# A change to a kernel

A Trainium2 kernel in raw Bass. Each change is traced through the code before it is run; then its result is given, and at the end why.

## The inputs

From the reference program:

~~~python
D_MODEL = 1024
BATCH = 1
SEQ = 512
DEPTH = 1
DEC_BATCH = 8
DEC_SEQ = 1
PAST_LEN = 2048
PAGE_SIZE = 128
H_A = 4
DK_A = 128
DV_A = 128
W_QK_A = H_A * DK_A
W_V_A = H_A * DV_A
C_CONV = 2 * W_QK_A + W_V_A
CONV_W = 4
CHUNK = 64
H_B = 8
HD_B = 64
W_B = H_B * HD_B
MOBA_BLOCK = 256
MOBA_TOPK = 3
Q_BLOCK = 64
ROPE_THETA = 500000.0
ROT_DIM = HD_B // 4
D_FF = 4 * D_MODEL
EPS = 1e-6
SPLIT_SIZES = (C_CONV, W_V_A, H_A, H_A, W_B, W_B, W_B, D_MODEL, D_MODEL)
N_IN = C_CONV + W_V_A + 2 * H_A + 3 * W_B + 2 * D_MODEL
F32 = jnp.float32
kernel_name = 'hybrid_gated_delta_moba_step'
_drawn_inputs = setup_inputs
def setup_inputs(seed: int = 0) -> dict:
    key = jax.random.key(seed)
    keys = jax.random.split(key, 20)
    n_pages = PAST_LEN // PAGE_SIZE
    n_pool = (DEC_BATCH * n_pages * 5) // 4
    def normal(k, shape, scale):
        return jax.random.normal(k, shape, F32) * scale
    def gain(k, shape):
        return 1.0 + normal(k, shape, 0.02)
    perm = jax.random.permutation(keys[4], n_pool)
    page_table = perm[:DEC_BATCH * n_pages].reshape(DEC_BATCH, n_pages).astype(jnp.int32)
    dt = jnp.exp(jax.random.uniform(keys[9], (DEPTH, H_A), F32, math.log(1e-3), math.log(1e-1)))
    return {
        'x_prompt': normal(keys[0], (BATCH, SEQ, D_MODEL), 1.0),
        'x_sample': normal(keys[1], (DEC_BATCH, DEC_SEQ, D_MODEL), 1.0),
        'cache_k': normal(keys[2], (DEPTH, n_pool, PAGE_SIZE, H_B, HD_B), 1.0),
        'cache_v': normal(keys[3], (DEPTH, n_pool, PAGE_SIZE, H_B, HD_B), 1.0),
        'page_table': page_table,
        'state_delta': normal(keys[5], (DEPTH, DEC_BATCH, H_A, DK_A, DV_A), 0.05),
        'state_conv': normal(keys[6], (DEPTH, DEC_BATCH, CONV_W - 1, C_CONV), 1.0),
        'norm1_w': gain(keys[7], (DEPTH, D_MODEL)),
        'w_in': normal(keys[8], (DEPTH, D_MODEL, N_IN), D_MODEL ** -0.5),
        'conv_w': normal(keys[10], (DEPTH, CONV_W, C_CONV), CONV_W ** -0.5),
        'a_log': jnp.log(jax.random.uniform(keys[11], (DEPTH, H_A), F32, 1.0, 16.0)),
        'dt_bias': dt + jnp.log(-jnp.expm1(-dt)),
        'delta_norm_w': gain(keys[12], (DEPTH, DV_A)),
        'w_proj_a': normal(keys[13], (DEPTH, W_V_A, D_MODEL), W_V_A ** -0.5),
        'w_proj_b': normal(keys[14], (DEPTH, W_B, D_MODEL), W_B ** -0.5),
        'w_out': normal(keys[15], (DEPTH, D_MODEL, D_MODEL), D_MODEL ** -0.5),
        'norm2_w': gain(keys[16], (DEPTH, D_MODEL)),
        'w_up': normal(keys[17], (DEPTH, D_MODEL, D_FF), D_MODEL ** -0.5),
        'w_down': normal(keys[18], (DEPTH, D_FF, D_MODEL), D_FF ** -0.5),
        'norm_f_w': gain(keys[19], (D_MODEL,)),
    }
def setup_inputs(seed=0):
    import zlib
    import numpy as np
    out = dict(_drawn_inputs(seed))
    spreads = {}
    factors = {'delta_norm_w': 65.478,
     'norm2_w': 9.353,
     'norm_f_w': 23.397,
     'cache_k': 4.447,
     'cache_v': 4.073}
    for name, (base, spread) in spreads.items():
        noise = np.random.default_rng([zlib.crc32(name.encode()), seed]).standard_normal(out[name].shape)
        drawn = base * np.exp(spread * noise) if base else spread * noise
        out[name] = jnp.asarray(drawn.astype(out[name].dtype))
    for name, factor in factors.items():
        out[name] = (out[name] * factor).astype(out[name].dtype)
    return out
~~~

## The kernel

This version passes the check below. Parts that the changes do not touch are left out, as marked.

~~~python
from contextlib import ExitStack
import numpy as np
import concourse.bass as bass
from concourse import mybir
ALU = mybir.AluOpType
ACT = mybir.ActivationFunctionType
AX = mybir.AxisListType
F32 = mybir.dt.float32
F32R = mybir.dt.float32r
I32 = mybir.dt.int32
U8 = mybir.dt.uint8
P = 128
DM = 1024
SEQ = 512
NS = 8
NT = SEQ + NS
KT = DM // P
# ... lines 18 to 21 left out
CC = 3 * HA * DA
CW = 4
HB, DB = 8, 64
WB = HB * DB
NBLK = 8
TOPK = 3
ROT = DB // 4
HALF = ROT // 2
DFF = 4 * DM
EPS = 1e-6
# ... lines 32 to 38 stand in the diff
Q_SCALE = DA ** -0.5
C_Z, C_BA, C_Q, C_K, C_V, C_GA, C_GB = 1536, 2048, 2056, 2568, 3080, 3592, 4616
# ... lines 41 to 43 left out
N1 = len(UNITS1)
U_GATE = N1
U_MERGE = U_GATE + 16
# ... lines 47 to 70 left out
    return order
GROUPS = NS * NPAGE // 2
# ... lines 73 to 79 stand in the diff
def constants():
    i = np.arange(P)
# ... lines 82 to 103 left out
class Link:
    def __init__(self, eng, sem):
        self.eng, self.sem, self.n = eng, sem, 0
    def __call__(self, ins):
        self.n = self.n + 1
        ins.then_inc(self.sem, 1)
        self.eng.wait_ge(self.sem, self.n)
def hybrid_step(nc, const_f, const_m, x_prompt, x_sample, cache_k, cache_v, page_table, state_delta, state_conv,
# ... lines 112 to 119 left out
    with ExitStack() as ctx:
        pos = [16512]
        def at(name, shape, dt=F32, offset=None):
            size = int(np.prod(shape[1:])) * (1 if dt == U8 else 4)
            if offset is None:
                offset = pos[0]
                pos[0] += (size + 31) // 32 * 32
            return nc.alloc_sbuf_tensor_at(name, shape, dt, offset=offset)
# ... lines 128 to 130 left out
        w_low = at("w_low", [P, 2, KT, P], F32R)
        sq_ = at("sqb", [P, 2, HA, DA], F32, split_at)
        vb1 = at("vb1", [P, WB], F32, split_at + 12800)
        xh = at("xh", [P, KT, NT], F32R)
        xl = at("xl", [P, KT, NT], F32R)
        hw = at("hw", [P, KT, NT], F32, split_at + 16384)
        yy = at("yy", [P, 4, DM], F32, split_at + 16384 + 16640)
        ht_at = pos[0]
        ht = at("ht", [P, KT, NT])
        gate_a = at("gate_a", [P, 8, NT], F32, ht_at)
        prob = at("prob", [P, 2, 512], F32, ht_at)
# ... lines 142 to 148 stand in the diff
        pt = at("pt", [1, P], I32)
        alog = at("alog", [P, HA])
# ... lines 151 to 163 left out
        tail = at("tail", [P, 12, 3 + NS])
# ... lines 165 to 186 left out
        onb_h = at("onb_h", [P, 4, NT], F32R)
        onb_l = at("onb_l", [P, 4, NT], F32R)
# ... lines 189 to 207 left out
        tm = at("tm", [P, NCH, CC], F32, r1 + 28672)
# ... lines 209 to 212 left out
        zs = at("zs", [P, 4, NT], F32, r1 + 53248)
        mts = at("mts", [NS, 3 * WB], F32, r1 + 53248)
        mq = at("mq", [P, 2, NT], F32, r1 + 77952)
# ... lines 216 to 242 left out
        ps = ctx.enter_context(nc.psum_tensor("ps", [P, 8 * 512], F32))
        def bank(b, n=512, rows=P):
            return ps[0:rows, b * 512:b * 512 + n]
        def unit_ps(b):
            return ps[:, b * 1024 + 256:b * 1024 + 256 + NT]
        ident, ones = cf[:, K_ID:K_ID + P], cf[:, K_ONE:K_ONE + P]
# ... lines 249 to 259 left out
        a_own, v_own, g_own = sem("a_own"), sem("v_own"), sem("g_own")
        w_split_hi, w_split_lo, unit_done = sem("w_split_hi"), sem("w_split_lo"), sem("unit_done")
        unit_out = sem("unit_out")
        names = """x_squares eps_set x_roots y_ready y_turned ht_turned ht_out xn_ready xh_out xl_out mq_turned mt_out mts_out vn_out rope_k
            k_prod k_red tap_out conv_out th_out silu_out tm_turned tm_out qk_turned qk_out att_sums att_max att_exp pt_turned
            pt_out att_pv onb_h_out onb_l_out sel_turned pv_done sq_out sq_red gu_ready gb_sums
# ... lines 266 to 270 left out
            hw_out yf_sums yf_root yf_inv ys_out ys_done y_act y_dve v_scaled vb_masked vb_turned vb_out att_norm att_turned""".split()
        S = {n: sem(n) for n in names}
        once = {
# ... lines 274 to 280 stand in the diff
        }
        once_sem = {engine: sem(f"{engine}_steps") for engine in once}
        once_at = {name: (engine, i) for engine, steps in once.items() for i, name in enumerate(steps)}
        once_done = dict.fromkeys(once, 0)
        def did(name):
            engine, i = once_at[name]
            assert once_done[engine] == i, name
            once_done[engine] += 1
            return once_sem[engine], 1
        def done(name):
            engine, i = once_at[name]
            return once_sem[engine], i + 1
# ... lines 293 to 307 left out
        def load_unit(eng, u):
            if u >= 4:
                eng.wait_ge(S_lo, u - 3)
            for half, src in enumerate(w_source(u)):
                eng.dma_start(w_raw[:, u % 4, 4 * half:4 * half + 4, :], src).then_inc(w_landed[u % 4], 16)
        S_hi, S_lo = w_split_hi, w_split_lo
        def split_high(act, u, base=0):
            s = u % 4
            act.wait_ge(w_landed[s], 32 * (u // 4 + 1) + base * 8)
            if not isinstance(base, int) or base + u >= 2:
                act.wait_ge(unit_done, base + (u - 1))
            act.activation(w_high[:, u % 2], w_raw[:, s], ACT.Copy).then_inc(S_hi, 1)
        def split_low(dve, u, base=0):
            dve.wait_ge(S_hi, base + (u + 1))
            dve.tensor_tensor(w_low[:, u % 2], w_raw[:, u % 4], w_high[:, u % 2].bitcast(F32),
                              ALU.subtract).then_inc(S_lo, 1)
        def product(pe, u, out, rhs_h, rhs_l, ks=range(KT), before_k=None, first=0, whole=None):
            n, last = whole or len(ks), None
            for i, k in enumerate(ks):
                if before_k is not None:
                    before_k(i)
                for w, x in ((w_high, rhs_h), (w_high, rhs_l), (w_low, rhs_h)):
                    for a, b in ((0, 256), (256, NT)):
                        last = pe.matmul(out[:, a:b], w[:, u % 2, k, :], x[:, i, a:b],
                                         start=(first + i == 0 and w is w_high and x is rhs_h),
# ... lines 333 to 343 stand in the diff
        def token_half(ap, half):
            return ap[:, 256 * half:256 * half + 256]
# ... lines 346 to 352 stand in the diff
        @block.sync
        def _(sp):
# ... lines 355 to 435 left out
            with sp.Fori(0, 4) as g:
                for i in range(16):
                    sp.wait_ge(S_lo, g * 16 + (U_MLP + i - 3))
# ... lines 439 to 452 left out
            sp.wait_ge(stored_kv, 16 * 4)
            sp.wait_ge(stored_cs, 16 * 2)
# ... lines 455 to 462 stand in the diff
            def by_head(ap):
                return ap.rearrange("p (h d) -> p h d", h=HA)
            def wide(ap):
                return bc(ap.rearrange("p (h o) -> p h o", o=1), [P, HA, DA])
            for stage, c in delta_order():
                if stage == "turn":
                    q, k, vv = (by_head(tm[:, c, i * 512:(i + 1) * 512]) for i in range(3))
                    if c == 0:
                        g.wait_ge(*done("gate_ready"))
                        g.wait_ge(S["tm_out"], 12)
# ... lines 473 to 485 left out
        def _(act):
# ... lines 487 to 490 left out
            act.dma_start(wr[R_CW:R_CW + 48, :], conv_w[0].rearrange("i (t p) -> (i t) p", p=P)).then_inc(wr_landed, 16)
# ... lines 492 to 506 left out
            for half in range(2):
                act.wait_ge(S["y_turned"], 3 + 2 * half)
                for i, k in enumerate(SPLIT_ORDER):
                    act.wait_ge(S["xl_out"], KT * half + max(i, 1))
                    A(token_half(xh[:, k], half), turned_half(k, half), ACT.Copy,
                      scale=fw[:, R_N1 + k:R_N1 + k + 1]).then_inc(S["xh_out"], 1)
            split_high(act, 1)
            def kept_raw(i):
                t, part = divmod(i, 2)
                n = P if t < 4 else NS
                act.wait_ge(S["ht_turned"], i + 1)
                A(ht[:, 4 * part:4 * part + 4, t * P:t * P + n],
                  bank(7).rearrange("p (k c) -> p k c", k=4)[:, :, 0:n], ACT.Copy).then_inc(S["ht_out"], 1)
            def turned_out(m):
                act.wait_ge(S["mq_turned"], m + 1)
                if m == 8:
                    act.wait_ge(*done("masks_out"))
                src = bank(4 + m % 2).rearrange("p (t c) -> p t c", t=4)
                dst = mtqk[:, :, m * P:(m + 1) * P] if m < 8 else mtv[:, :, (m - 8) * P:(m - 7) * P]
# ... lines 526 to 532 stand in the diff
            def head_out(n):
                act.wait_ge(S["qk_turned"], n + 1)
                A((qt if n < 4 else kt)[:, n % 4], bank(7), ACT.Copy, scale=ATT_SCALE if n < 4 else 1.0)\
                    .then_inc(S["qk_out"], 1)
            for u, (kind, j, _) in enumerate(UNITS1[:U_C]):
                split_high(act, u + 2)
                act.wait_ge(unit_done, u + 1)
                if kind in "qkv":
                    m = m_of[u]
                    if m >= 2:
                        act.wait_ge(S["mq_turned"], m - 1)
                    A(mq[:, m % 2], mix_ps(u), ACT.Copy).then_inc(unit_out, 1)
                    if kind == "v":
                        act.wait_ge(unit_out, u + 1)
                        A(vnew_s[:, j], mq[:, m % 2, SEQ:NT], ACT.Copy).then_inc(S["vn_out"], 1)
                        act.wait_ge(S["vn_out"], j + 1)
                else:
# ... lines 550 to 555 stand in the diff
                if u == 4:
                    act.wait_ge(S["ht_out"], 10)
                    act.dma_start(ht_dram, ht[:]).then_inc(ht_kept, 16)
                if u == 7:
                    act.wait_ge(*done("ba_out"))
                    A(beta[:], ba[:, :, 0:HA], ACT.Tanh, scale=0.5).then_inc(*did("sig_out"))
                    link(A(alog[:], alog[:], ACT.Exp))
                    act.wait_ge(*done("sp_in"))
# ... lines 564 to 603 stand in the diff
                if n >= 2:
                    act.wait_ge(S["pt_turned"], n - 1)
                A(prob[:, n % 2, 0:N], score_bank(n, N), ACT.Exp, bias=nbias[:, n % 3:n % 3 + 1],
                  accum_out=rs[:, n:n + 1]).then_inc(S["att_exp"], 1)
            def attention_high(c):
# ... lines 609 to 617 stand in the diff
            act.dma_start(k_sample[0].rearrange("b s h d -> (b s) (h d)"), mts[:, WB:2 * WB])\
                .then_inc(stored_kv, 16)
            act.wait_ge(ht_kept, 16)
            exp_scores(0)
# ... lines 622 to 634 stand in the diff
                    else:
                        z_tanh(m)
                    if 1 <= m <= NC12:
                        conv_turned_out(m - 1)
                    split_high(act, U_C + m + 2)
                elif 2 <= n <= 2 * NC12:
                    conv_tanh((n - 2) // 2)
                if n == 1:
                    act.wait_ge(S["mt_out"], 12)
                    act.wait_ge(S["mts_out"], 12)
                    act.dma_start(v_prompt[0, 0].rearrange("(t p) h d -> p t (h d)", p=P), mtv[:])\
# ... lines 646 to 652 stand in the diff
                u = U_GATE + n
                if n < 4:
                    load_unit(act, u + 4)
                act.wait_ge(unit_done, u + 1)
                if n not in (6, 7):
                    split_high(act, u + 2)
                if n == 0:
                    act.wait_ge(S["pt_turned"], NA)
# ... lines 661 to 666 stand in the diff
            act.wait_ge(*done("tail_turned"))
            act.wait_ge(S["k_prod"], GROUPS)
            A(cst[:], ps[0:3 + NS, 5 * 512:5 * 512 + CC], ACT.Copy).then_inc(*did("tail_out"))
            act.wait_ge(*done("tail_out"))
# ... lines 671 to 673 left out
            A(lg[:], lg[:], ACT.Exp, scale=ATT_SCALE).then_inc(*did("lg_exp"))
            A(own[:], own[:], ACT.Exp, scale=ATT_SCALE).then_inc(*did("own_exp"))
            act.wait_ge(*done("gc_out"))
            A(egc[:], gc[:], ACT.Exp).then_inc(*did("egc_out"))
            for c in range(NCH):
                A(sq4[:, c].rearrange("p a d -> p (a d)"), tm[:, c, 0:2 * HA * DA], ACT.Square).then_inc(S["sq_out"], 1)
# ... lines 680 to 682 left out
            A(qks[:], qks[:], ACT.Sqrt).then_inc(*did("ssr_out"))
# ... lines 684 to 687 left out
            for stage, c in delta_order():
# ... lines 689 to 698 left out
                elif stage == "turn":
                    act.wait_ge(S["q_turned"], c + 1)
                    A(Dm[:, p], by_head(bank(4 + 2 * p)), ACT.Copy).then_inc(S["qt_out"], 1)
                    act.wait_ge(S["ktr_turned"], c + 1)
                    A(Em[:, p], by_head(bank(5 + 2 * p)), ACT.Copy).then_inc(S["kt_out"], 1)
                    act.wait_ge(S["qg_turned"], c + 1)
                    A(qgt[:, p], by_head(bank(p)), ACT.Copy).then_inc(S["qgt_out"], 1)
                elif stage == "start":
                    act.wait_ge(S["e_turned"], c + 1)
                    A(Em[:, p], by_head(bank(4 + 2 * p)), ACT.Copy).then_inc(S["e_out"], 1)
                elif stage.startswith("left"):
                    act.wait_ge(S[f"lv_q{p}"], n_lv)
                    A(sq_[:, p], by_head(bank(p)), ACT.Copy).then_inc(S[f"lv_q_out{p}"], 1)
                elif stage == "inverse_k":
                    act.wait_ge(S["wt_sums"], c + 1)
                    A(Dm[:, p], by_head(bank(p)), ACT.Copy).then_inc(S["wt_out"], 1)
                elif stage == "new_v":
# ... lines 716 to 718 left out
                    A(vnew[:], by_head(bank(4 + 2 * p)), ACT.Copy).then_inc(S["vn_new"], 1)
# ... lines 720 to 725 left out
                elif stage == "keep_out":
# ... lines 727 to 729 left out
                    A(ona_h[:, :, c * P:(c + 1) * P], An[:, p], ACT.Copy).then_inc(S["ona_h_out"], 1)
# ... lines 731 to 807 left out
        def _(v):
            link = Link(v, v_own)
            TT, TS, STT = v.tensor_tensor, v.tensor_scalar, v.scalar_tensor_tensor
            link(v.memset(ba[:], 0.0))
            v.memset(eps[:], EPS).then_inc(S["eps_set"], 1)
            for i, t in enumerate(TILES):
# ... lines 814 to 817 left out
                if i == 1:
                    v.wait_ge(*done("fw_turned"))
                    link(v.tensor_copy(fw[:], ps[:, 1024:1024 + R_N]))
                    TS(fw[:, R_CW:R_NF], fw[:, R_CW:R_NF], 0.5, None, ALU.mult).then_inc(*did("fw_out"))
# ... lines 822 to 829 left out
            TT(xl[:, :, SEQ:NT], xn[:, 0, 0:KT * NS].rearrange("p (k b) -> p k b", k=KT),
               xh[:, :, SEQ:NT].bitcast(F32), ALU.subtract).then_inc(S["xl_out"], 1)
            split_low(v, 0)
            for half in range(2):
                for i, k in enumerate(SPLIT_ORDER):
                    v.wait_ge(S["xh_out"], KT * half + i + 2)
                    STT(token_half(xl[:, k], half), turned_half(k, half), fw[:, R_N1 + k:R_N1 + k + 1],
                        token_half(xh[:, k], half).bitcast(F32), ALU.mult, ALU.subtract).then_inc(S["xl_out"], 1)
            split_low(v, 1)
            v.wait_ge(*done("scr_turned"))
            for i in range(3):
                ins = v.tensor_copy(xp4[:, :, :, i],
                                    bank(5, 12 * 24).rearrange("p (t b i) -> p t b i", t=12, i=3)[:, :, :, i])
                if i == 2:
                    ins.then_inc(*did("scr_out"))
# ... lines 845 to 856 left out
            def rotate(x, cos, sin, tmp):
# ... lines 858 to 864 left out
                return TT(x2, ts[2], ts[3], ALU.add)
            def sample_rotate(first):
                x = mts[:, first:first + WB].rearrange("b (h d) -> b h d", d=DB)
# ... lines 868 to 870 left out
            def prompt_rotate(half):
                x = mtqk[:, :, half * WB:(half + 1) * WB].rearrange("p t (h d) -> p t h d", d=DB)
                tmp = [rtmp[:, i].rearrange("p (t h d) -> p t h d", t=4, d=HALF) for i in range(2)]
                c4 = [bc(rope[:, 0:4, o:o + HALF].rearrange("p t (o d) -> p t o d", o=1), [P, 4, HB, HALF])
                      for o in (0, HALF)]
# ... lines 876 to 883 stand in the diff
                    if back < 3:
                        link(ins)
                    else:
                        ins.then_inc(S["conv_out"], 1)
# ... lines 888 to 897 stand in the diff
                split_low(v, u + 2)
                if u > 0 and UNITS1[u - 1][0] in "qkv":
                    m = (u - 1) - (1 if u - 1 > 4 else 0)
                    v.wait_ge(S["mq_turned"], m + 1)
                    v.tensor_copy(mts[:, m * P:(m + 1) * P], bank(6, P, NS)).then_inc(S["mts_out"], 1)
                if u == 4:
                    v.wait_ge(S["mts_out"], 4)
# ... lines 905 to 909 left out
                if u in (6, 10):
                    v.wait_ge(S["ht_out"], 10)
                    v.wait_ge(S["mt_out"], 4 if u == 6 else 8)
                    prompt_rotate(u // 10).then_inc(S["rope_k"], 1)
                    v.wait_ge(S["rope_k"], 1 + u // 10)
                if u == 11:
                    v.wait_ge(S["mts_out"], 8)
# ... lines 917 to 925 left out
                if u == 8:
                    v.wait_ge(*done("sp_out"))
                    link(TS(gg[:], gg[:], 0.0, None, ALU.max))
                    link(TT(gg[:], gg[:], gt[:], ALU.add))
                    link(TT(gg[:], gg[:], bc(alog[:].rearrange("p (o h) -> p o h", o=1), [P, 5, HA]), ALU.mult))
                    link(TS(gg[:], gg[:], -1.0, None, ALU.mult))
                    v.wait_ge(*done("sig_out"))
                    link(TS(beta[:], beta[:], 0.5, 0.5, ALU.mult, ALU.add))
                    TS(nbeta[:], beta[:], -1.0, None, ALU.mult).then_inc(*did("gate_ready"))
                reduce_keys(n_red, keys_in_unit(u))
# ... lines 936 to 942 stand in the diff
                if q_t:
                    v.wait_ge(S["att_norm"], q_t)
                link(v.reciprocal(rrs[:], rs[:, HB * q_t:HB * (q_t + 1)]))
# ... lines 946 to 952 stand in the diff
                v.wait_ge(S["att_sums"], n + 1)
                link(TT(score_bank(n)[:, N - P:N], score_bank(n)[:, N - P:N], cf[:, K_CAUS:K_CAUS + P], ALU.add))
# ... lines 955 to 958 left out
            v.wait_ge(S["mq_turned"], 12)
            v.tensor_copy(mts[:, 11 * P:12 * P], bank(6, P, NS)).then_inc(S["mts_out"], 1)
            maxima(0)
            maxima(1)
            for n in range(NA):
                q_t, h = divmod(n, HB)
# ... lines 965 to 967 left out
                if n % 2 and m < NC12:
                    conv(m)
                if n % 2 == 0 and n:
                    split_low(v, U_C + m + 2)
                reduce_keys(n_red, keys_in_step(n))
                n_red += keys_in_step(n)
                if n % 2 == 0 and n:
                    if m < NC12:
                        conv_silu(m)
                    else:
# ... lines 978 to 984 stand in the diff
            normalise_rows(3)
            attention_low(3)
            for i in range(GATES_KEYS):
                share = (GROUPS - n_red) // (GATES_KEYS - i)
                split_low(v, U_GATE + i + 2)
                reduce_keys(n_red, share)
                n_red += share
            for half in range(2):
# ... lines 993 to 995 left out
                ins = v.tensor_reduce(s1[:, 8 + 4 * half:12 + 4 * half], src, AX.X, ALU.add)
                if half:
                    ins.then_inc(*did("sel_red"))
# ... lines 999 to 1031 left out
            TT(lg[:].rearrange("p b h g -> p (b h g)"), lg[:].rearrange("p b h g -> p (b h g)"), ps[:, 4 * 512:6 * 512],
               ALU.add).then_inc(*did("lg_biased"))
            v.wait_ge(*done("lg_exp"))
            link(v.tensor_reduce(s1[:], lg[:].rearrange("p b h g -> p (b h) g"), AX.X, ALU.add))
            v.wait_ge(*done("own_exp"))
# ... lines 1037 to 1044 left out
            for c in range(NCH):
                v.wait_ge(S["sq_out"], c + 1)
                v.tensor_reduce(qks[:, c], sq4[:, c], AX.X, ALU.add).then_inc(S["sq_red"], 1)
# ... lines 1048 to 1079 left out
            for stage, c in delta_order():
# ... lines 1081 to 1102 left out
                elif stage == "products":
# ... lines 1104 to 1106 left out
                    for h in range(HA):
                        ins = STT(An[:, p, h], head4(bank(4 + 2 * p))[:, h], nbeta[:, c, h:h + 1], An[:, p, h],
# ... lines 1109 to 1127 left out
                elif stage == "new_state":
# ... lines 1129 to 1131 left out
                    else:
# ... lines 1133 to 1135 left out
                        for h in range(HA):
                            ins = STT(st[:, (c + 1) % 2, h], st[:, c % 2, h], glx[:, c, h:h + 1],
# ... lines 1138 to 1147 left out
                elif stage == "keep_out":
                    v.wait_ge(S["on_turned"], c + 1)
                    for h in range(HA):
                        ins = STT(An[:, p, h], head4(bank(4 + 2 * p))[:, h], fw[:, R_DN:R_DN + 1],
# ... lines 1152 to 1303 left out
            for t, turned, first in ((3, 2, 3072), (1, 5, 0)):
                v.wait_ge(S["yt_turned"], turned)
                TS(yy[:, t], ps[:, first:first + DM], rstd[:, t:t + 1], None, ALU.mult).then_inc(S["y_dve"], 1)
        @block.tensor
        def _(pe):
            mm, tr = pe.matmul, pe.transpose
            def turn4(dst_bank, srcs, n=P):
                for i, s in enumerate(srcs):
                    last = tr(bank(dst_bank)[:, i * P:(i + 1) * P], s, ident)
                return last
            pe.wait_ge(id_landed, 16)
            for i, t in enumerate(TILES):
# ... lines 1316 to 1323 left out
                if t == 4:
                    pe.wait_ge(wr_landed, 16 * 5)
                    tr(ps[:, 1024:1024 + R_N], wr[:], cf[0:R_N, K_ID:K_ID + R_N]).then_inc(*did("fw_turned"))
            def turn_raw(i):
                t, part = divmod(i, 2)
# ... lines 1329 to 1331 left out
                else:
                    pe.wait_ge(unit_out, 1)
# ... lines 1334 to 1337 left out
            def first_unit():
                pe.wait_ge(S["xl_out"], 1 + KT)
                for half, (a, b) in enumerate(((0, 256), (256, NT))):
                    for i, k in enumerate(SPLIT_ORDER):
                        if half:
                            pe.wait_ge(S["xl_out"], 1 + KT + i + 1)
# ... lines 1344 to 1347 left out
                last.then_inc(unit_done, 1)
# ... lines 1349 to 1352 left out
            def turn_moba(m):
                u = m if m < 4 else m + 1
                pe.wait_ge(unit_out, u + 1)
                if m >= 2:
                    pe.wait_ge(S["mt_out"], m - 1)
                if m >= 1:
                    pe.wait_ge(S["mts_out"], m)
                if m == 1:
                    pe.wait_ge(*done("scr_out"))
                turn4(4 + m % 2, [mq[:, m % 2, t * P:(t + 1) * P] for t in range(4)])
                tr(bank(6, P, NS), mq[:, m % 2, SEQ:NT], ident).then_inc(S["mq_turned"], 1)
            def turn_conv(j):
# ... lines 1365 to 1372 stand in the diff
                    pe.wait_ge(*done("ba_out"))
                pe.wait_ge(S["rope_k"], 1 + n // 4)
                if n:
                    pe.wait_ge(S["qk_out"], n)
                turn4(7, [mtqk[:, t, n * P:(n + 1) * P] for t in range(4)]).then_inc(S["qk_turned"], 1)
            for u, (kind, j, _) in enumerate(UNITS1[:U_C]):
                pe.wait_ge(S_lo, u + 1)
                if u >= 2:
                    pe.wait_ge(unit_out, u - 1)
                if u == 0:
                    first_unit()
                elif u <= 5:
                    product(pe, u, unit_ps(u % 2), xh, xl,
# ... lines 1386 to 1392 stand in the diff
                    for t in range(5):
                        n = P if t < 4 else NS
                        last = tr(bank(7)[0:n, 8 * t:8 * t + 8], baf[:, t * P:t * P + n], cf[0:8, K_ID:K_ID + 8])
                    last.then_inc(*did("ba_turned"))
# ... lines 1397 to 1420 stand in the diff
                              whole=KT, first=first)
                if last == KT:
                    end.then_inc(unit_done, 1)
            def scores(n):
                q_t, h = divmod(n, HB)
# ... lines 1426 to 1468 stand in the diff
                    turn_rows_out(n // HB - 1)
# ... lines 1470 to 1483 stand in the diff
            for n in range(1, GATES_KEYS):
                gate(n)
            pe.wait_ge(S["k_red"], GROUPS)
            pe.wait_ge(*done("tail_out"))
            for b in range(NS):
                last = tr(bank(4 + b // 4)[:, (b % 4) * P:(b % 4 + 1) * P], lg[:, b].rearrange("p h g -> p (h g)"), ident)
# ... lines 1490 to 1492 left out
            tr(bank(6, P, NS), s1[:, 0:8], ident)
            tr(bank(6, 2 * P, NS)[:, P:2 * P], s1[:, 8:16], ident).then_inc(*did("sel2_turned"))
# ... lines 1495 to 1509 left out
            pe.wait_ge(*done("lg_exp"))
# ... lines 1511 to 1539 left out
            for stage, c in delta_order():
# ... lines 1541 to 1543 left out
                def part(i):
# ... lines 1545 to 1664 left out
            for j in range(8):
# ... lines 1666 to 1671 left out
                product(pe, u, unit_ps(u % 2), mh, ml,
                        before_k=(lambda k: pe.wait_ge(S["ml_out"], k + 1)) if j == 0 else None).then_inc(unit_done, 1)
# ... lines 1674 to 1736 left out
~~~

## The check

Each version is built for the chip and then run in the instruction-level simulator with its race detector on. The run must end, and the outputs must be finite and agree with the reference within bounds. A version can fail by a data race, a semaphore race, a deadlock, NaN or inf, wrong values, a read of memory that it has not written, or a refusal by the build. The simulator fills memory that was never written with NaN and refuses most reads of bytes that still belong to an earlier tile.

## Change 1, to the kernel above

~~~diff
--- before.py
+++ after.py
@@ -32,7 +32,7 @@
 BIG = 1e30
 CHUNK = 128
 NCH = SEQ // CHUNK
-NORM_AT, TURN_AT, HIGH_AT, LOW_AT = 1, 2, 3, 4
+NORM_AT, TURN_AT = 0, 2
 GATES_KEYS = 6
 NA = HB * SEQ // P
 ATT_SCALE = DB ** -0.5
@@ -73,7 +73,7 @@
 U_C, U_Z, U_TURN = 13, 25, 7
 NC12, NWOVEN = U_Z - U_C, N1 - U_C
 def keys_in_unit(u):
-    return 0 if u < 8 else 2
+    return 0 if u < 8 else 3
 def keys_in_step(n):
     return 2 if n % 8 == 5 else 1
 R_N1, R_N2, R_CW, R_DN, R_NF, R_N = 0, 8, 16, 64, 65, 73
@@ -142,7 +142,6 @@
         probt = at("probt", [P, 2, 512], F32, ht_at + 4096)
         cvr = at("cvr", [P, 2, SEQ], F32, ht_at + 8192)
         att_n = at("att_n", [P, WB], F32, ht_at + 12288)
-        th = at("th", [P, SEQ], F32, ht_at + 14336)
         cf = at("cf", [P, K_N])
         cm = at("cm", [P, 2, LEVELS, P], U8)
         fw = at("fw", [P, R_N])
@@ -274,7 +273,7 @@
             "vector": """fw_out scr_out masks_out rope_q ba_out sp_in gate_ready own_out z_out0 z_out1 z_out2 z_out3 sel_red bias_ready
                 lg_biased row_sums den_out gc_out ssr_in sm_conv sm_silu sm_ms sm_bd sm_decay sm_dlt sm_bdo
                 sm_oms sm_on os_ready os_l inv_ready""".split(),
-            "scalar": """sig_out sp_out tails_kept z_th0 z_th1 z_th2 z_th3 tail_out lg_exp own_exp egc_out ssr_out sm_tanh sm_sq sm_root sm_bdin
+            "scalar": """sig_out sp_out tail_out lg_exp own_exp egc_out ssr_out sm_tanh sm_sq sm_root sm_bdin
                 sm_t1o sm_osq sm_oroot sm_oh os_h""".split(),
             "tensor": """fw_turned scr_turned ba_turned tail_turned sel2_turned bias_sums den_sums gc_sums sm_sums
                 sm_bsums sm_kv sm_o sm_osum ss_sums""".split(),
@@ -333,11 +332,10 @@
                                          stop=(first + i == n - 1 and w is w_low), skip_group_check=True)
             return last
         def score_bank(n, cols=512):
-            return bank(n % 2, cols)
-        def rows_bank(q_t):
-            return bank(5 + 2 * (q_t % 2))
-        def woven_ps():
-            return unit_ps(1)
+            return bank(4 + n % 2, cols)
+        turn_bank, rows_bank = bank(6), bank(7)
+        def woven_ps(m):
+            return unit_ps((U_C + m) % 2)
         def turned_half(k, half):
             first = 2048 * (1 - half) + 256 * k
             return ps[:, first:first + 256]
@@ -346,7 +344,7 @@
         def mix_ps(u):
             return unit_ps(u % 2 if u else 3)
         def gate_ps(n):
-            return unit_ps(n % 2)
+            return unit_ps((U_GATE + n) % 2)
         def value_page(r, i):
             return 4 * (2 * (r % 2) + i) + r // 2
         block = ctx.enter_context(nc.Block())
@@ -455,8 +453,19 @@
         @block.gpsimd
         def _(g):
             g.wait_ge(qb_landed, 16)
+            behind = {}
+            taken = 0
+            for u in range(U_C):
+                behind[taken + 1] = u + 3
+                taken += keys_in_unit(u)
+            for n in range(NA):
+                if n and n % 2 == 0:
+                    behind[taken + keys_in_step(n)] = U_C + 2 + n // 2
+                taken += keys_in_step(n)
             for b in range(NS):
                 for r in range(8):
+                    if b * 8 + r in behind and b:
+                        g.wait_ge(S_lo, behind[b * 8 + r])
                     g.wait_ge(kv_landed[r % 4], b * 64 + 32 * (r // 4 + 1))
                     g.tensor_tensor(ring[:, r % 4], ring[:, r % 4], bc(qb[:, b:b + 1, :], [P, 2, WB]), ALU.mult)\
                         .then_inc(S["k_prod"], 1)
@@ -526,7 +535,7 @@
                 A(dst, src, ACT.Copy).then_inc(S["mt_out"], 1)
             def conv_turned_out(j):
                 act.wait_ge(S["tm_turned"], j + 1)
-                A(tm[:, :, j * P:(j + 1) * P], bank(6).rearrange("p (t c) -> p t c", t=4), ACT.Copy)\
+                A(tm[:, :, j * P:(j + 1) * P], turn_bank.rearrange("p (t c) -> p t c", t=4), ACT.Copy)\
                     .then_inc(S["tm_out"], 1)
             m_of = {u: (j if kind == "q" else 4 + j if kind == "k" else 8 + j)
                     for u, (kind, j, _) in enumerate(UNITS1) if kind in "qkv"}
@@ -550,6 +559,8 @@
                     A(baf[:], unit_ps(u % 2)[0:8, :], ACT.Copy).then_inc(unit_out, 1)
                 if u - 1 in m_of:
                     turned_out(m_of[u - 1])
+                if u == 12:
+                    head_out(5)
                 if u < 5:
                     kept_raw(2 * u)
                     kept_raw(2 * u + 1)
@@ -564,40 +575,27 @@
                     link(A(gt[:], gt[:], ACT.Exp, scale=-1.0))
                     A(gt[:], gt[:], ACT.Ln, bias=1.0).then_inc(*did("sp_out"))
                 if U_TURN <= u:
-                    head_out(u - U_TURN)
-            def unit_raw(m):
+                    head_out(u - U_TURN + u // 12)
+            def conv_taps(m):
                 act.wait_ge(unit_done, U_C + m + 1)
-                if m < 2:
-                    act.wait_ge(S["mq_turned"], 11 + m)
-                elif m - 2 < NC12:
-                    act.wait_ge(S["conv_out"], m - 1)
-                else:
-                    act.wait_ge(*done(f"z_out{m - 2 - NC12}"))
-                A(mq[:, m % 2], woven_ps(), ACT.Copy).then_inc(unit_out, 1)
-            def conv_taps(m):
-                act.wait_ge(unit_out, U_C + m + 1)
                 if m >= 2:
                     act.wait_ge(S["tm_turned"], m - 1)
-                A(cvr[:, m % 2], mq[:, m % 2, 0:SEQ], ACT.Copy, scale=fw[:, R_CW + 36 + m:R_CW + 37 + m])\
+                A(cvr[:, m % 2], woven_ps(m)[:, 0:SEQ], ACT.Copy, scale=fw[:, R_CW + 36 + m:R_CW + 37 + m])\
                     .then_inc(S["tap_out"], 1)
-                ins = A(tail[:, m], mq[:, m % 2, SEQ - 3:NT], ACT.Copy)
-                if m == NC12 - 1:
-                    ins.then_inc(*did("tails_kept"))
+                A(tail[:, m], woven_ps(m)[:, SEQ - 3:NT], ACT.Copy).then_inc(unit_out, 1)
             def conv_tanh(m):
                 act.wait_ge(S["conv_out"], m + 1)
-                if m:
-                    act.wait_ge(S["silu_out"], m)
-                A(th[:], cvr[:, m % 2], ACT.Tanh).then_inc(S["th_out"], 1)
+                act.wait_ge(unit_out, U_C + m + 1)
+                A(woven_ps(m)[:, 0:SEQ], cvr[:, m % 2], ACT.Tanh).then_inc(S["th_out"], 1)
             def z_tanh(m):
-                act.wait_ge(unit_out, U_C + m + 1)
-                A(zs[:, m - NC12], mq[:, m % 2], ACT.Tanh, scale=0.5)\
-                    .then_inc(*did(f"z_th{m - NC12}"))
+                act.wait_ge(unit_done, U_C + m + 1)
+                A(zs[:, m - NC12], woven_ps(m), ACT.Tanh, scale=0.5).then_inc(unit_out, 1)
             def turned_probs(n):
                 act.wait_ge(S["pt_turned"], n + 1)
                 if n >= 2:
                     act.wait_ge(S["att_pv"], n - 1)
                 M = (n // HB + 1) * P
-                A(probt[:, n % 2, 0:M], bank(4, M), ACT.Copy).then_inc(S["pt_out"], 1)
+                A(probt[:, n % 2, 0:M], bank(6, M), ACT.Copy).then_inc(S["pt_out"], 1)
             def exp_scores(n):
                 N = (n // HB + 1) * P
                 act.wait_ge(S["att_max"], n + 1)
@@ -609,9 +607,10 @@
                 act.wait_ge(S["att_turned"], c + 1)
                 if c == 0:
                     act.wait_ge(stored_kv, 64)
-                A(onb_h[:, :, c * P:(c + 1) * P], rows_bank(c).rearrange("p (t c) -> p t c", t=4),
+                A(onb_h[:, :, c * P:(c + 1) * P], turn_bank.rearrange("p (t c) -> p t c", t=4),
                   ACT.Copy).then_inc(S["onb_h_out"], 1)
             turned_out(11)
+            head_out(7)
             act.wait_ge(S["rope_k"], 3)
             act.dma_start(k_prompt[0, 0].rearrange("(t p) h d -> p t (h d)", p=P), mtqk[:, :, WB:])\
                 .then_inc(stored_kv, 16)
@@ -622,13 +621,9 @@
             for n in range(NA):
                 q_t, h = divmod(n, HB)
                 m = (n - 1) // 2
-                if n % 2:
-                    unit_raw(m)
-                if n < 2:
-                    head_out(6 + n)
+                turned_probs(n)
                 if n + 1 < NA:
                     exp_scores(n + 1)
-                turned_probs(n)
                 if n % 2:
                     if m < NC12:
                         conv_taps(m)
@@ -646,7 +641,7 @@
                         .then_inc(stored_kv, 16)
                     act.dma_start(v_sample[0].rearrange("b s h d -> (b s) (h d)"), mts[:, 2 * WB:])\
                         .then_inc(stored_kv, 16)
-                if h == HIGH_AT and q_t >= 1:
+                if h == TURN_AT and q_t >= 1:
                     attention_high(q_t - 1)
             attention_high(3)
             def gate(n):
@@ -661,6 +656,7 @@
                     act.wait_ge(S["att_pv"], NA)
                     act.wait_ge(S["tm_turned"], NC12)
                     act.wait_ge(S["att_turned"], 4)
+                    act.wait_ge(*done("z_out2"))
                 A((gate_a if n < 8 else gate_b)[:, n % 8], gate_ps(n), ACT.Tanh, scale=0.5).then_inc(S["gate_out"], 1)
             for n in range(GATES_KEYS):
                 gate(n)
@@ -876,8 +872,8 @@
                 return rotate(x, c4[0], c4[1], [tmp[0][:, :, 0:8], tmp[0][:, :, 8:16], tmp[1][:, :, 0:8], tmp[1][:, :, 8:16]])
             def conv(m):
                 v.wait_ge(S["tap_out"], m + 1)
-                v.wait_ge(unit_out, U_C + m + 1)
-                c, x = cvr[:, m % 2], mq[:, m % 2]
+                v.wait_ge(unit_done, U_C + m + 1)
+                c, x = cvr[:, m % 2], woven_ps(m)
                 w = [fw[:, R_CW + 12 * i + m:R_CW + 12 * i + m + 1] for i in range(CW)]
                 for back in (1, 2, 3):
                     ins = STT(c[:, back:SEQ], x[:, 0:SEQ - back], w[3 - back], c[:, back:SEQ], ALU.mult, ALU.add)
@@ -888,10 +884,11 @@
             def conv_silu(m):
                 v.wait_ge(S["th_out"], m + 1)
                 v.wait_ge(S["conv_out"], m + 1)
-                STT(cvr[:, m % 2], th[:], 1.0, cvr[:, m % 2], ALU.add, ALU.mult).then_inc(S["silu_out"], 1)
+                STT(cvr[:, m % 2], woven_ps(m)[:, 0:SEQ], 1.0, cvr[:, m % 2], ALU.add, ALU.mult)\
+                    .then_inc(S["silu_out"], 1)
             def z_silu(m):
-                v.wait_ge(*done(f"z_th{m - NC12}"))
-                STT(zs[:, m - NC12], zs[:, m - NC12], 1.0, mq[:, m % 2], ALU.add, ALU.mult)\
+                v.wait_ge(unit_out, U_C + m + 1)
+                STT(zs[:, m - NC12], zs[:, m - NC12], 1.0, woven_ps(m), ALU.add, ALU.mult)\
                     .then_inc(*did(f"z_out{m - NC12}"))
             n_red = 0
             for u, (kind, j, _) in enumerate(UNITS1[:U_C]):
@@ -936,7 +933,7 @@
                 n_red += keys_in_unit(u)
             def attention_low(c):
                 v.wait_ge(S["onb_h_out"], c + 1)
-                TT(onb_l[:, :, c * P:(c + 1) * P], rows_bank(c).rearrange("p (t c) -> p t c", t=4),
+                TT(onb_l[:, :, c * P:(c + 1) * P], turn_bank.rearrange("p (t c) -> p t c", t=4),
                    onb_h[:, :, c * P:(c + 1) * P].bitcast(F32), ALU.subtract).then_inc(S["onb_l_out"], 1)
             def normalise_rows(q_t):
                 v.wait_ge(S["att_exp"], HB * (q_t + 1))
@@ -946,7 +943,7 @@
                 if q_t:
                     v.wait_ge(S["att_turned"], q_t)
                 v.wait_ge(S["att_pv"], HB * (q_t + 1))
-                TT(att_n[:].rearrange("p (h d) -> p h d", h=HB), rows_bank(q_t).rearrange("p (h d) -> p h d", h=HB),
+                TT(att_n[:].rearrange("p (h d) -> p h d", h=HB), rows_bank.rearrange("p (h d) -> p h d", h=HB),
                    bc(rrs[:].rearrange("p (h o) -> p h o", o=1), [P, HB, DB]), ALU.mult).then_inc(S["att_norm"], 1)
             def maxima(n):
                 N = (n // HB + 1) * P
@@ -978,7 +975,7 @@
                         z_silu(m)
                 if h == NORM_AT and q_t >= 1:
                     normalise_rows(q_t - 1)
-                if h == LOW_AT and q_t >= 1:
+                if h == TURN_AT and q_t >= 1:
                     attention_low(q_t - 1)
             split_low(v, U_GATE + 1)
             z_silu(NWOVEN - 1)
@@ -1365,8 +1362,7 @@
                 pe.wait_ge(S["silu_out"], j + 1)
                 if j:
                     pe.wait_ge(S["tm_out"], j)
-                else:
-                    pe.wait_ge(S["mts_out"], 12)
+                pe.wait_ge(S["pt_out"], 2 * j + 4)
                 turn4(6, [cvr[:, j % 2, t * P:(t + 1) * P] for t in range(4)]).then_inc(S["tm_turned"], 1)
             def turn_moba_heads(n):
                 if n == 0:
@@ -1386,7 +1382,8 @@
                             before_k=lambda k: turn_raw(2 * u - 2 + k // 4) if k in (2, 6) else None)\
                         .then_inc(unit_done, 1)
                 else:
-                    product(pe, u, unit_ps(u % 2), xh, xl).then_inc(unit_done, 1)
+                    product(pe, u, unit_ps(u % 2), xh, xl,
+                            before_k=lambda k: turn_moba_heads(5) if u == 12 and k == 4 else None).then_inc(unit_done, 1)
                 if u == 5:
                     pe.wait_ge(unit_out, 5)
                     pe.wait_ge(S["ht_out"], 10)
@@ -1397,24 +1394,29 @@
                 if u >= 1 and UNITS1[u - 1][0] in "qkv":
                     turn_moba((u - 1) - (1 if u - 1 > 4 else 0))
                 if U_TURN <= u:
-                    turn_moba_heads(u - U_TURN)
-            def half_unit(i):
-                m, second = divmod(i, 2)
+                    turn_moba_heads(u - U_TURN + u // 12)
+            def quarter_unit(i):
+                m, part = divmod(i, 4)
                 u = U_C + m
-                if not second:
+                if part == 0:
                     pe.wait_ge(S_lo, u + 1)
-                    pe.wait_ge(unit_out, u if m else u - 1)
-                first = 4 * second
-                end = product(pe, u, woven_ps(), xh[:, first:first + 4], xl[:, first:first + 4],
-                              range(first, first + 4), whole=KT, first=first)
-                if second:
+                    if m < 2:
+                        pe.wait_ge(unit_out, u - 1)
+                    elif m < NC12 + 2:
+                        pe.wait_ge(S["silu_out"], m - 1)
+                    else:
+                        pe.wait_ge(*done(f"z_out{m - 2 - NC12}"))
+                first = 2 * part
+                end = product(pe, u, woven_ps(m), xh[:, first:first + 2], xl[:, first:first + 2],
+                              range(first, first + 2), whole=KT, first=first)
+                if part == 3:
                     end.then_inc(unit_done, 1)
             def gate(n, first=0, last=KT):
                 u = U_GATE + n
                 if first == 0:
                     pe.wait_ge(S_lo, u + 1)
-                    if n == 1:
-                        pe.wait_ge(unit_out, N1)
+                    if n < 2:
+                        pe.wait_ge(*done(f"z_out{2 + n}"))
                     elif n >= 2:
                         pe.wait_ge(S["gate_out"], n - 1)
                 end = product(pe, u, gate_ps(n), xh[:, first:last], xl[:, first:last], range(first, last),
@@ -1426,43 +1428,50 @@
                 r, N = slice(64 * (h % 2), 64 * (h % 2) + 64), (q_t + 1) * P
                 if n >= 2:
                     pe.wait_ge(S["att_exp"], n - 1)
+                if n < 2:
+                    pe.wait_ge(S["mt_out"], 11 + n)
                 if n == 0:
-                    pe.wait_ge(unit_out, U_C)
-                if n < HB:
-                    pe.wait_ge(S["qk_out"], 5 + h // 2)
+                    pe.wait_ge(S["qk_out"], 8)
                 mm(score_bank(n, N), qt[r, h // 2, q_t * P:(q_t + 1) * P], kt[r, h // 2, 0:N], start=True, stop=True)\
                     .then_inc(S["att_sums"], 1)
             def turn_probs(n):
                 pe.wait_ge(S["att_exp"], n + 1)
                 if n >= 1:
                     pe.wait_ge(S["pt_out"], n)
+                else:
+                    pe.wait_ge(S["mts_out"], 12)
+                if n % HB == TURN_AT + 1 and n >= HB:
+                    pe.wait_ge(S["onb_l_out"], n // HB)
+                if n >= 4 and n % 2 == 0:
+                    pe.wait_ge(S["tm_out"], min(NC12, n // 2 - 1))
                 for t in range(n // HB + 1):
-                    last = tr(bank(4)[:, t * P:(t + 1) * P], prob[:, n % 2, t * P:(t + 1) * P], ident)
+                    last = tr(bank(6)[:, t * P:(t + 1) * P], prob[:, n % 2, t * P:(t + 1) * P], ident)
                 last.then_inc(S["pt_turned"], 1)
             def pv_prompt(n):
                 q_t, h = divmod(n, HB)
                 pe.wait_ge(S["pt_out"], n + 1)
-                if h == 0 and q_t >= 2:
-                    pe.wait_ge(S["onb_l_out"], q_t - 1)
-                if n == 0:
-                    pe.wait_ge(S["mt_out"], 12)
+                if h == 0 and q_t:
+                    pe.wait_ge(S["att_norm"], q_t)
                 for t in range(q_t + 1):
-                    last = mm(rows_bank(q_t)[:, h * DB:(h + 1) * DB], probt[:, n % 2, t * P:(t + 1) * P],
+                    last = mm(rows_bank[:, h * DB:(h + 1) * DB], probt[:, n % 2, t * P:(t + 1) * P],
                               mtv[:, t, h * DB:(h + 1) * DB], start=(t == 0), stop=(t == q_t), skip_group_check=True)
                 last.then_inc(S["att_pv"], 1)
             def turn_rows_out(q_t):
                 pe.wait_ge(S["att_norm"], q_t + 1)
-                turn4(5 + 2 * (q_t % 2), [att_n[:, t * P:(t + 1) * P] for t in range(4)]).then_inc(S["att_turned"], 1)
-            half_unit(0)
+                pe.wait_ge(S["pt_out"], min(NA, HB * (q_t + 1) + TURN_AT + 1))
+                turn4(6, [att_n[:, t * P:(t + 1) * P] for t in range(4)]).then_inc(S["att_turned"], 1)
+            quarter_unit(0)
+            quarter_unit(1)
             turn_moba(11)
+            turn_moba_heads(7)
             scores(0)
             scores(1)
             for n in range(NA):
-                if n < 2:
-                    turn_moba_heads(6 + n)
                 turn_probs(n)
                 if n + 2 < NA:
                     scores(n + 2)
+                if n + 1 < 2 * NWOVEN:
+                    quarter_unit(2 * n + 2)
                 if n >= 1:
                     pv_prompt(n - 1)
                 if n % HB == TURN_AT and n >= HB:
@@ -1470,14 +1479,14 @@
                 if n % 2 and 3 <= n <= 2 * NC12 + 1:
                     turn_conv((n - 3) // 2)
                 if n + 1 < 2 * NWOVEN:
-                    half_unit(n + 1)
+                    quarter_unit(2 * n + 3)
             gate(0)
             pv_prompt(NA - 1)
             turn_rows_out(3)
             pe.wait_ge(S["pt_out"], NA)
             pe.wait_ge(S["onb_l_out"], 4)
             pe.wait_ge(S["tm_out"], NC12)
-            pe.wait_ge(*done("tails_kept"))
+            pe.wait_ge(unit_out, U_C + NC12)
             for t in range(12):
                 last = tr(ps[0:3 + NS, 5 * 512 + t * P:5 * 512 + (t + 1) * P], tail[:, t, :], ident)
             last.then_inc(*did("tail_turned"))
~~~

### Trace

1. Hunks in order.
 - Constants: `NORM_AT, TURN_AT = 0, 2`; `HIGH_AT` and `LOW_AT` go.
 - `keys_in_unit` goes from 2 to 3 for u >= 8.
 - `th` (SBUF) is removed; `tails_kept` and `z_th*` leave the scalar step list.
 - Banks: scores move from 0/1 to 4/5; turned rows, probs and conv share bank 6; attention rows take bank 7; woven units alternate `unit_ps(0/1)`; gates use `(U_GATE + n) % 2`.
 - GpSimd gains waits on `S_lo` through `behind`.
 - ACT: head 5 at u == 12, head 7 after the loop; `unit_raw` (the copy to `mq`) is removed; taps, tail, tanh and z read PSUM directly.
 - DVE: conv, silu, z_silu and normalise read the new banks.
 - PE: head 5 inside unit 12's product, quarter units, and new waits in `scores`, `turn_probs`, `pv_prompt`, `turn_rows_out`, `gate` and the tail turn.

2. Bank map. `unit_ps(0)` is columns 256..775, banks 0 and 1. `unit_ps(1)` is 1280..1799, banks 2 and 3. Scores in 4/5, turns in 6 and rows in 7 are disjoint from both. `U_C` = 13, so woven m = 0 is in banks 2/3 and m = 1 in 0/1.

3. Heads. `u - U_TURN + u // 12` gives 0..4 for u = 7..11 and 6 for u = 12, with 5 inside product 12 and 7 after `turn_moba(11)`. Could head 5 block unit 12? It needs `qk_out` 5, from ACT's `head_out(4)` at u = 11, before ACT's `split_high(14)` waits on `unit_done` 13. Head 6 on PE needs `qk_out` 6; ACT runs `head_out(5)` after `turned_out(10)`, and PE issues `turn_moba(10)` before head 6. Head 7 needs `head_out(6)`. No cycle. The transposes write bank 7 while product 12 writes 0/1, so no accumulation bits are shared.

4. First scores. `scores(0)` in bank 4 waits `mt_out` 11 (the reader of `turn_moba(10)`), and `scores(1)` in bank 5 waits `mt_out` 12. `qk_out` 8 also frees bank 7 for `pv_prompt`. The removed `mt_out` 12 wait of `pv_prompt(0)` is covered by `scores(1)`, earlier on PE. `turn_probs(0)` waits `mts_out` 12, which frees bank 6 of the sample turns.

5. Quarter units. Quarters 0, 1 precede the loop and step n gives 2n+2, 2n+3; n = 30 gives 62, 63, so 64 = 4 * 16. Start is at k = 0, stop at k = 7 through `whole=KT`. Slot reuse: m = 0 waits `unit_out` 12 (unit 11); m = 2 waits `silu_out` 1; m = 13 waits `silu_out` 12; m = 14, 15 wait z_out0, z_out1. Gates 0, 1 wait z_out2, z_out3, matching units 27 (banks 2/3) and 28 (banks 0/1). Each is the last reader of its slot.

6. Bank 6 sharing. At odd n = 2j+3, `turn_conv(j)` waits `pt_out` 2j+4 = n+1. The next even `turn_probs` waits `tm_out` (2j+4)/2 - 1 = j+1. At n = 8q+2, `turn_rows_out` waits `pt_out` 8q+3, and `turn_probs(8q+3)` waits `onb_l_out` q. For n = 10: `pt_out` 11, then n = 11 waits `onb_l_out` 1. ACT does `turned_probs(n)` before `attention_high`, so the order exists and has no cycle.

7. Bank 7. At n = 8 DVE's normalise needs `att_pv` 8; PE issues `pv_prompt(7)` at n = 8. `pv_prompt(8)` at n = 9 waits `att_norm` 1. Closed. The tail turn writes banks 5..7 after `onb_l_out` 4, `pt_out` 32, `tm_out` 12 and `unit_out` 25; the last is the twelfth tail.

8. GpSimd waits. At unit u DVE has run `split_low(u + 2)`, giving `S_lo` u+3, before it reduces that unit's keys; `behind[taken + 1] = u + 3` gates only the second of them. In the loop, even n gives `split_low(14 + n/2)`, so `S_lo` 15 + n/2, equal to `U_C + 2 + n // 2`, and it gates the first key of step n+1. Totals are 15 + 36 = 51, leaving 13 for the gates. No cycle in printed lines. The sync queue's pacing is left out, so its part stays open.

9. The conv chain, m = 0. ACT waits `unit_done` 14, runs the tap from `woven_ps(0)[:, 0:512]` and increments `tap_out` to 1. Its next instruction is `A(tail[:, m], woven_ps(m)[:, SEQ - 3:NT], ACT.Copy).then_inc(unit_out, 1)`, reading columns 1789..1799 in bank 3. DVE's `conv(0)` waits `tap_out` 1 and `unit_done` 14, then reads `x[:, 0:SEQ - back]`: for back = 1, columns 1280..1790, banks 2 and 3. Does anything order the tail read with that read? `unit_out` 14 is what the tail increments, and the hunk replaced `v.wait_ge(unit_out, U_C + m + 1)` by `unit_done`. The tail waits on nothing from DVE. So an ACT read and a DVE read of bank 3, all 128 partitions, are unordered, and both become ready at the same event.

10. Is a read against a read a conflict? The Trainium skill's PSUM page says any two engines on one bank and quadrant at once raise `PSUM_COLLISION`, ScalarE-read with VectorE-read included, with wrong data for the readers. Before the change tail and conv both read `mq` in SBUF, where this rule did not apply. The kernel elsewhere guards such a pair: in the x split ACT waits `S["xl_out"]` at `KT * half + max(i, 1)`, a wait that no data dependency needs, and both engines walk `SPLIT_ORDER`. That fits keeping two readers out of one bank. The pair repeats for m = 0..11, with bank 1 for odd m.

11. The rest of the chain. `conv_tanh` waits `conv_out` and `unit_out` before writing over the unit; `conv_silu` waits `th_out`; `z_silu` waits `unit_out`, so z's two reads are ordered. STT takes one PSUM tensor and one SBUF tensor, which is legal. `th`'s bytes have no remaining user in the diff. `cvr` reuse waits `tm_turned` m-1.

12. Weighing. Slot reuse, bank 6 and bank 7 close, and no deadlock shows in the printed order. The one fault is the ACT tail read beside the DVE conv read in bank 3, first at m = 0. It is unordered on every schedule, though a checker that ignores two reads would let it through. The forecast is a PSUM bank conflict, reported as a race.

Verdict before the run: it fails with a data race (chance of passing: 36 in 100).

### Result

The version failed with a data race.

~~~text
PsumBankConflict: PSUM bank conflict (core 0): DVE READ(ps) and the earlier Activation READ(ps) both use PSUM bank 3, partitions 0-31, and nothing orders them: the earlier instruction is Activation instruction #109 and engine DVE is only synchronized with Activation instructions through #108.
Prior Instruction I-3446 : ACT Activation out=[dt.float32@tail_82_set:[[132, 128], [1, 11]]] in=[dt.float32@ps_set+1789:[[4096, 128], [1, 11]], 0, 1, 0] func=ActivationFunctionType.Copy  update:S[unit_out]++1
Current Instruction I-4747 : DVE TensorScalarPtr wait:S[unit_done]>=14 out=[dt.float32@cvr_62_set+1:[[1024, 128], [1, 511]]] in=[dt.float32@ps_set+1280:[[4096, 128], [1, 511]], dt.float32@fw_66_set+40:[[73, 128], [1, 1]], dt.float32@cvr_62_set+1:[[1024, 128], [1, 511]]] op0=AluOpType.mult reverse0=False op1=AluOpType.add reverse1=False apply_transpose=False is_tensor_scalar_addr=False is_scalar_tensor_tensor=True is_tensor_tensor_scan=False negate_second_output=False  update:S[v_own]++1
~~~

## Trying a fix

Steps 9 and 10 found this fault. Activation #109 is the tail read at `ps_set+1789`, `update:S[unit_out]++1`; the DVE instruction is the first STT of `conv(0)` from `ps_set+1280`, with `S[unit_done]>=14`. Both use bank 3. `conv` must wait for the tail, so its `unit_done` wait becomes `unit_out`.

~~~diff
--- before.py
+++ after.py
@@ -873,5 +873,5 @@
             def conv(m):
                 v.wait_ge(S["tap_out"], m + 1)
-                v.wait_ge(unit_done, U_C + m + 1)
+                v.wait_ge(unit_out, U_C + m + 1)
                 c, x = cvr[:, m % 2], woven_ps(m)
                 w = [fw[:, R_CW + 12 * i + m:R_CW + 12 * i + m + 1] for i in range(CW)]
~~~

The twelve tails increment `unit_out` to 14 through 25 in ACT order, so each `conv(m)` starts after its own tail, and through ACT's wait also after `unit_done`. The tail follows the tap with no wait between, so no cycle is added. `conv_tanh` and `z_silu` are already ordered, and banks 6 and 7 close in the trace. The risk is a second fault that the first hid, in the left-out sync queue or the later overlays. Chance of passing: 77 in 100.

The patched version passed the check.

The pass confirms that `unit_out` in `conv` removes the reported conflict and brings out no second fault in this check; the patched version was not run on a chip. The patch cures the fault by ordering each `conv(m)` behind its own tail. It gives up only the overlap of those two, and no other part of the change.

## Why change 1 failed

The deciding rule comes from the Trainium skill's PSUM page and the message: two engines on one bank and quadrant need an order, two reads included. Before the change `mq` in SBUF kept these reads outside that rule, and the old `unit_out` came from the copy to `mq`. A chip is exposed to `PSUM_COLLISION` and wrong data; whether the two reads overlap in the bank depends on timing and was not run.

The trace in hindsight. The trace's forecast was right, and step 9 decided it by setting the tail's `unit_out` beside the conv's `unit_done`. Step 10 supplied the rule.

Step 8 is false where it says that `behind[taken + 1] = u + 3` "gates only the second of them" for each unit. The keys for units 8, 9 and 10 are 1, 4 and 7, all with b = 0, and `and b` skips them; of the units from 8 on, only 11 and 12 (keys 10 and 13) wait. Step 1 is false where it lists tanh among the ACT reads of PSUM: `conv_tanh` reads `cvr` in SBUF and writes `woven_ps(m)`, as step 11 has it. Step 11's line on `th` holds for the name only, since `ht` and `gate_a`, both placed at `ht_at`, span its bytes. The fault is untouched by these.

The result settles step 12's doubt about "a checker that ignores two reads". Step 8 left the sync queue open, as its lines are left out; the patched version's pass shows no deadlock there in this check.

To carry over. When a change moves an operand from SBUF to PSUM, check every pair of accesses by two different engines (TensorE, ScalarE, VectorE) to the same bank and quadrant for a semaphore order, two reads included, and check which instruction now increments each awaited semaphore.
